# A change to a kernel

A Trainium2 kernel in raw Bass. Each change is traced through the code before it is run; then its result is given, and at the end why.

## The inputs

From the reference program:

~~~python
D_MODEL = 1024
BATCH = 1
SEQ = 512
DEPTH = 1
DEC_BATCH = 8
DEC_SEQ = 1
PAST_LEN = 2048
PAGE_SIZE = 128
DA_HEADS = D_MODEL // 256
DA_QK = 64
DA_V = 2 * DA_QK
DA_QCOLS = DA_HEADS * 2 * DA_QK
DA_COLS = 2 * DA_QCOLS + DA_HEADS * DA_V
DA_SCALE = DA_QK ** -0.5
RW_DIM = D_MODEL // 2
RW_HEAD = 64
RW_HEADS = RW_DIM // RW_HEAD
RW_W_LORA = 64
RW_A_LORA = 64
RW_G_LORA = 128
RW_PROJ = 3 * RW_DIM + RW_W_LORA + RW_A_LORA + RW_G_LORA
RW_GN_EPS = 64e-5
IN_COLS = DA_COLS + RW_PROJ
MIX_WIDTH = DA_HEADS * DA_V + RW_DIM
D_FF = ((8 * D_MODEL // 3 + 127) // 128) * 128
ROPE_THETA = 10000.0
QBLOCK = 128
ALPHA = (2 * DEPTH) ** 0.25
BETA = (8 * DEPTH) ** -0.25
LN_EPS = 1e-5
NEG = -1e30
kernel_name = 'hymba_diffattn_rwkv7_macaron_deepnorm_step'
~~~

The reference program's inputs, by name, type and shape:

~~~text
x_prompt: float32 [1, 512, 1024]
x_sample: float32 [8, 1, 1024]
cache_k: float32 [1, 160, 128, 4, 128]
cache_v: float32 [1, 160, 128, 4, 128]
state_wkv: float32 [1, 8, 8, 64, 64]
state_shift: float32 [1, 8, 1, 1792]
page_table: int32 [8, 16]
ffa_w_gu: float32 [1, 1024, 5632]
ffa_w_down: float32 [1, 2816, 1024]
ffb_w_gu: float32 [1, 1024, 5632]
ffb_w_down: float32 [1, 2816, 1024]
ln1_g: float32 [1, 1024]
ln1_b: float32 [1, 1024]
ln2_g: float32 [1, 1024]
ln2_b: float32 [1, 1024]
ln3_g: float32 [1, 1024]
ln3_b: float32 [1, 1024]
w_in: float32 [1, 1024, 3328]
w_out: float32 [1, 1024, 1024]
da_lq1: float32 [1, 64]
da_lk1: float32 [1, 64]
da_lq2: float32 [1, 64]
da_lk2: float32 [1, 64]
da_subln_g: float32 [1, 128]
rw_mu: float32 [1, 1792]
rw_w0: float32 [1, 512]
rw_w2: float32 [1, 64, 512]
rw_a0: float32 [1, 512]
rw_a2: float32 [1, 64, 512]
rw_g2: float32 [1, 128, 512]
rw_k_k: float32 [1, 512]
rw_k_a: float32 [1, 512]
rw_r_k: float32 [1, 8, 64]
rw_lnx_g: float32 [1, 512]
rw_lnx_b: float32 [1, 512]
~~~

## The kernel

This version passes the check below. Parts that the changes do not touch are left out, as marked.

~~~python
import math
import numpy as np
import concourse.bass as bass
from concourse import mybir
from contextlib import ExitStack
P = 128
# ... lines 7 to 12 stand in the diff
DA_HEADS, DA_QK = 4, 64
RW_DIM, RW_PROJ = 512, 1792
RC = RW_PROJ // P
IN_CHUNKS = 3 * DA_HEADS + RC
PAST, PAGE = 2048, 128
PAGES = PAST // PAGE
POOL = 160
ALPHA = 2 ** 0.25
LN_EPS = 1e-5
GN_EPS = 64e-5
LAM_INIT = 0.8 - 0.6 * math.exp(-0.0)
SCALE = DA_QK ** -0.5
NEG = -1e30
CH = 64
NCH = SEQ // CH
LEVELS = (1, 2, 4, 8, 16, 32)
# ... lines 29 to 42 left out
GROUP, RING_GROUPS = 4, 2
QUARTERS = PAGES // GROUP
class Product:
    def __init__(self, body, times, before=None):
        self.body, self.times = body, times
        self.block0 = before.block0 + before.times * len(before.body) if before else 0
        used = [0] * 4
        for _, _, sets, begins, _ in body:
            for s in sets:
                used[s] += begins
        self.used = used
        self.used0 = [a + before.times * b for a, b in zip(before.used0, before.used)] if before else [0] * 4
        self.slabs = 2 * len(body)
    def block(self, i, b):
        return i * len(self.body) + (self.block0 + b)
    def raw_slot(self, b):
        return (self.block0 + b) % 2
    def raw_count(self, i, b):
        return i * (8 * len(self.body)) + 16 * ((self.block0 + b) // 2 + 1)
    def slab(self, i, k):
        return i * self.slabs + (2 * self.block0 + k)
    def slot(self, k):
        return (2 * self.block0 + k) % 4
    def set_uses(self, i, k):
        s = self.body[k // 2][2][k % 2]
        begun = sum(blk[3] for blk in self.body[:k // 2 + 1] if s in blk[2])
        return i * self.used[s] + (self.used0[s] + begun - 1)
PAIR_BODY = [(0, DC, (0, 1), True, True), (0, DC, (2, 3), True, True)]
DOWN_BODY = [(sum(DOWN_K[:r]), DOWN_K[r], sets, r == 0, r == 3) for sets in ((0, 1), (2, 3)) for r in range(4)]
def wait_from_one(eng, sem, value):
    if not isinstance(value, int) or value > 0:
        eng.wait_ge(sem, value)
def layer(nc, x_in, gu_a, down_a, w_in, w_out, gu_b, down_b, consts, vecs, lams, lora, g2,
          cache_k, cache_v, pages, state_in, shift_in,
          y_out, k_out, v_out, wkv_out, shift_out, wkv_s_out):
    f32, f32r, i32 = mybir.dt.float32, mybir.dt.float32r, mybir.dt.int32
    ALU, ACT, AX = mybir.AluOpType, mybir.ActivationFunctionType, mybir.AxisListType
    up_a = Product(PAIR_BODY, FC // 2)
    dn_a = Product(DOWN_BODY, 2, up_a)
    inp = Product(PAIR_BODY, 6, dn_a)
    inp_tail = Product(PAIR_BODY[:1], 1, inp)
    outp = Product(PAIR_BODY, 2, inp_tail)
    up_b = Product(PAIR_BODY, FC // 2, outp)
    dn_b = Product(DOWN_BODY, 2, up_b)
    hi_dram = nc.dram_tensor("trunk_hi", (P, DC, TOK), f32, kind="Internal").ap()
    lo_dram = nc.dram_tensor("trunk_lo", (P, DC, TOK), f32, kind="Internal").ap()
    ctx = ExitStack()
    with ctx:
        def sb(name, shape, dt=f32, to=ctx):
            return to.enter_context(nc.sbuf_tensor(name, shape, dt))
        def sem(name):
# ... lines 94 to 101 stand in the diff
        trunk.close()
        mixing = ExitStack()
        U = sb("head_tiles", [P, 11, TOK], f32, mixing)
        BD = [sb(f"blocks_{n}", [P, NCH, P], f32, mixing) for n in "abkrv"]
        TT, MT, RBT, RKT, PP, PT, YY, EE = (
            sb(n, [P, NCH, P], f32, mixing)
            for n in ("t_turned", "m_turned", "rb_turned", "rk_turned", "inverse", "inverse_turned", "level_y", "level_e"))
        TK = {n: sb(f"tokens_{c}", [P, NCH, P], f32, mixing) for n, c in ((1, "b"), (2, "k"), (4, "v"))}
        LAST = sb("last_state", [P, P], f32, mixing)
        mixing.close()
        region = sb("first_region", [P, 4 * (11 * TOK + (5 + 8 + 3) * NCH * P + P)], mybir.dt.uint8)
        Y = sb("y_sum", [P, DC, TOK])
        SCR = sb("scratch", [P, 6, TOK])
        VEC = sb("feature_vectors", [P, NVEC])
        MEAN = sb("mean_weights", [P, P])
# ... lines 117 to 128 stand in the diff
        PG = [sb(f"cache_pages{n}", [P, GROUP, 512]) for n in range(RING_GROUPS)]
        XWA = sb("decay_rate_inputs", [P, TOK])
        XSG = sb("gate_inputs", [P, TOK])
        LORA, LG2 = sb("lora_w2_a2", [P, P]), sb("lora_g2", [P, P])
        LAMV, LAM = sb("lambda_vectors", [P, 256]), sb("lambda", [P, 8])
        SHIFT = sb("shift_rows", [P, RC, DEC])
        ID2 = sb("stacked_identity", [P, 64])
        TABLE = sb("page_ids", [1, DEC * PAGES], i32)
        SM = sb("decode_small", [P, 16])
        QZ = sb("query_columns", [P, DA_HEADS, DEC, 32])
        WZ = QZ[:, :, :, :].rearrange("p h b c -> p (h b c)").rearrange("p (n c) -> p n c", c=64)
        CW = sb("weight_columns", [P, 64])
        SM8 = sb("own_values", [P, 32])
        WO, ZERO = sb("own_weights", [P, 64]), sb("zeros", [P, P])
        SMP = sb("prompt_small", [P, 8])
        PV, PVS, GAIN = sb("pair_vectors", [P, 10]), sb("pair_vectors_s", [P, 10]), sb("gains", [P, NCH])
        sems = {}
        def g(name):
            if name not in sems:
                sems[name] = sem(name)
            return sems[name]
        raw_ready = [sem(f"raw_ready{n}") for n in range(2)]
        split_hi, split_lo, slab_used = sem("split_hi"), sem("split_lo"), sem("slab_used")
        acc_free = [sem(f"acc_free{n}") for n in range(4)]
        tables_in, consts_set = sem("tables_in"), sem("consts_set")
        x_loaded = [sem(f"x_loaded{n}") for n in range(DC // 2)]
        x_hi, x_ready = sem("x_hi_done"), sem("x_ready")
        gated, hidden, h_hi, h_ready = sem("gated"), sem("hidden"), sem("h_hi"), sem("h_ready")
        y_ready, y_part = sem("y_ready"), sem("y_part")
        mean_done, centered, squared, var_done, std_done, rstd_done, scaled = (
# ... lines 159 to 164 stand in the diff
            return acc[s][:, :, 0:HALF]
        def load_weights(sp, pr, i, src):
            for b, (k0, nk, _, _, _) in enumerate(pr.body):
                wait_from_one(sp, split_lo, 2 * (pr.block(i, b) - 1))
                slot = pr.raw_slot(b)
                sp.dma_start(RAW[slot][:, 0:nk, :], src(i, b)).then_inc(raw_ready[slot], 16)
        def split_high(act, pr, i, k):
            b = k // 2
            nk, slot = pr.body[b][1], pr.raw_slot(b)
            act.wait_ge(raw_ready[slot], pr.raw_count(i, b))
            wait_from_one(act, slab_used, pr.slab(i, k) - 3)
            nc.scalar.activation(WH[pr.slot(k)][:, 0:nk, :], RAW[slot][:, 0:nk, P * (k % 2):P * (k % 2) + P],
                                 ACT.Copy).then_inc(split_hi, 1)
        def split_low(dve, pr, i, k):
            b = k // 2
            nk, slot = pr.body[b][1], pr.raw_slot(b)
# ... lines 181 to 187 stand in the diff
                pe.wait_ge(split_lo, pr.slab(i, k) + 1)
                if begins:
                    wait_from_one(pe, acc_free[s], pr.set_uses(i, k))
                tiles = order if order and k == 0 else list(range(nk))
# ... lines 192 to 213 stand in the diff
        def gate_up_vector(dve, pr, u, i, split, drain):
# ... lines 215 to 236 stand in the diff
                                           op1=ALU.add).then_inc(y_ready, 1)
        def down_tensor(pe, pr, u):
# ... lines 239 to 249 stand in the diff
                    split_low(dve, pr, i, k)
                    for e, c in ((6, 0), (7, 1), (14, 2), (15, 3)):
                        if k == min(e + 4, pr.slabs - 1):
                            residual(dve, pr, i, e, i * 4 + c, 2 * ALPHA)
        def norm_tensor(pe, n):
            pe.wait_ge(y_ready, DC * n + 6)
            pe.wait_ge(g("chunks_summed"), (DC - 2) * (n + 1))
            for a in range(2):
                nc.tensor.matmul(acc[0][:, a, 0:HALF], MEAN[:, :], SCR[:, 5, HALF * a:HALF * a + HALF],
                                 start=True, stop=False)
            pe.wait_ge(y_ready, DC * n + DC)
            for a in range(2):
                mm = nc.tensor.matmul(acc[0][:, a, 0:HALF], MEAN[:, :], Y[:, DC - 1, HALF * a:HALF * a + HALF],
                                      start=False, stop=True)
            mm.then_inc(mean_done, 1)
            for c in range(DC):
                pe.wait_ge(squared, DC * n + c + 1)
                for a in range(2):
                    mm = nc.tensor.matmul(acc[1][:, a, 0:HALF], MEAN[:, :],
                                          SCR[:, 2 + c % 2, HALF * a:HALF * a + HALF],
                                          start=c == 0, stop=c == DC - 1)
                mm.then_inc(var_done, 1)
        def norm_pool(pool, n):
            if n:
                pool.wait_ge(mean_done, n)
            for c in range(1, DC - 1):
# ... lines 276 to 278 left out
                pool.tensor_tensor(SCR[:, 5, :], Y[:, 0, :] if c == 1 else SCR[:, 5, :], Y[:, c, :], ALU.add)\
                    .then_inc(g("chunks_summed"), 1)
        def norm_scalar(act, n, following=None, out=None):
            if following:
                for k in range(4):
                    split_high(act, following, 0, k)
            for c in range(DC):
# ... lines 286 to 288 left out
                nc.scalar.activation(SCR[:, 2 + c % 2, :], Y[:, c, :], ACT.Square).then_inc(squared, 1)
            act.wait_ge(var_done, DC * n + DC)
            nc.scalar.activation(halves(SCR[:, 4, :]), accv(1), ACT.Sqrt, bias=EPS[:, n:n + 1]).then_inc(std_done, 1)
            for c in range(DC):
                act.wait_ge(scaled, DC * n + c + 1)
                bias = VEC[:, V_LN + (2 * n + 1) * DC + c:V_LN + (2 * n + 1) * DC + c + 1]
                if out is None:
                    nc.scalar.activation(XH[:, c, :], Y[:, c, :], ACT.Identity, bias=bias).then_inc(x_hi, 1)
                else:
                    nc.scalar.activation(Y[:, c, :], Y[:, c, :], ACT.Identity, bias=bias).then_inc(x_hi, 1)
        def norm_vector(dve, n, following=None, last=False):
            if following:
                for k in range(4):
                    split_low(dve, following, 0, k)
            dve.wait_ge(mean_done, n + 1)
            for c in range(DC):
                nc.vector.tensor_tensor(halves(Y[:, c, :]), halves(Y[:, c, :]), accv(0),
                                        ALU.subtract).then_inc(centered, 1)
            dve.wait_ge(std_done, n + 1)
            nc.vector.reciprocal(SCR[:, 5, :], SCR[:, 4, :]).then_inc(rstd_done, 1)
            dve.wait_ge(rstd_done, n + 1)
            for c in range(DC):
                g = V_LN + 2 * n * DC + c
                nc.vector.scalar_tensor_tensor(out=Y[:, c, :], in0=Y[:, c, :], scalar=VEC[:, g:g + 1],
                                               in1=SCR[:, 5, :], op0=ALU.mult, op1=ALU.mult).then_inc(scaled, 1)
                if not last and c >= 1:
                    low_part(dve, n, c - 1)
            if not last:
                low_part(dve, n, DC - 1)
        def low_part(dve, n, c):
            b = V_LN + (2 * n + 1) * DC + c
            dve.wait_ge(x_hi, DC * (n + 1) + c + 1)
            nc.vector.scalar_tensor_tensor(out=XL[:, c, :], in0=Y[:, c, :], scalar=VEC[:, b:b + 1],
# ... lines 322 to 330 stand in the diff
                for k in range(4):
                    if split:
                        split_high(act, inp, i, k)
                    if drain:
                        to_projected(act, inp, i - 1, k, (i - 1) * 4 + k)
            with act.Fori(1, inp.times) as i:
                step(i, True, True)
            for k in range(4):
                if k < 2:
                    split_high(act, inp_tail, 0, k)
                to_projected(act, inp, inp.times - 1, k, 4 * (inp.times - 1) + k)
            for k in range(2):
                to_projected(act, inp_tail, 0, k, 4 * inp.times + k)
        def gate_up(step, eng, pr, u):
            step(eng, pr, u, 1, True, True)
            with eng.Fori(2, pr.times) as i:
# ... lines 347 to 355 stand in the diff
            for s in range(4):
                eng.wait_ge(acc_free[s], outp.used0[s])
        def const(c, n=P):
            return CONST[:, c:c + n]
        def bank(n):
            return acc[n // 2][:, n % 2, :]
        def shift(dve, chain, out, c, last, mu):
            tmp, cur = SCR[:, 5, :], pj(c)
            nc.vector.tensor_tensor(tmp[:, 1:SEQ], cur[:, 0:SEQ - 1], cur[:, 1:SEQ], ALU.subtract)
            nc.vector.tensor_scalar(tmp[:, 0:1], cur[:, 0:1], -1.0, None, ALU.mult)
            chain(nc.vector.tensor_tensor(tmp[:, SEQ:TOK], last, cur[:, SEQ:TOK], ALU.subtract))
            return nc.vector.scalar_tensor_tensor(out=out, in0=tmp, scalar=mu, in1=cur, op0=ALU.mult, op1=ALU.add)
        class Chain:
            def __init__(self, eng, sem, turn=0, per_turn=0, before=0):
                self.eng, self.sem, self.turn, self.per_turn, self.n, self.before = eng, sem, turn, per_turn, 0, before
            def __call__(self, ins):
                self.n += 1
                ins.then_inc(self.sem, 1)
                self.eng.wait_ge(self.sem, self.turn * self.per_turn + (self.before + self.n))
            def end(self):
                assert self.n == self.per_turn, (self.sem.name, self.n)
        def prelude_tensor(pe):
            projected(pe)
            pe.wait_ge(g("consts_in"), 16)
            for c in range(2 * DA_HEADS):
                if c >= 4:
                    pe.wait_ge(g("rope_sin"), c - 3)
                for a in range(2):
                    mm = nc.tensor.matmul(acc[c % 4][:, a, 0:HALF], const(C_SWAP), PROJ[:, c, HALF * a:HALF * a + HALF],
# ... lines 385 to 387 left out
        def prelude_pool(pool):
# ... lines 389 to 391 left out
            for c in range(2 * DA_HEADS):
                if c >= 2:
                    pool.wait_ge(g("roped"), c - 1)
                pool.tensor_tensor(SCR[:, 2 + c % 2, :], PROJ[:, c, :], COS, ALU.mult).then_inc(g("rope_cos"), 1)
        def prelude_vector(dve):
# ... lines 397 to 404 left out
            nc.vector.tensor_tensor(ID2[:, :], const(C_ID, 64), const(C_ID + 64, 64), ALU.add)
            for c in range(2 * DA_HEADS):
                dve.wait_ge(g("rope_swapped"), c + 1)
                nc.vector.tensor_tensor(halves(SCR[:, c % 2, :]), accv(c % 4), halves(SIN),
# ... lines 409 to 411 left out
                nc.vector.tensor_tensor(PROJ[:, c, :], SCR[:, c % 2, :], SCR[:, 2 + c % 2, :], ALU.add)\
# ... lines 413 to 415 left out
            chain(nc.vector.tensor_scalar(LAM[:, 4:5], LAM[:, 0:1], -LAM_INIT, None, ALU.add))
# ... lines 417 to 429 left out
        LOGITS = Y[:, :, :].rearrange("p (x c) n -> p x c n", x=2)[:, :, 2:4, 0:SEQ]
        def logits(q):
            return LOGITS[:, q // 2, q % 2, :]
        def decode_loads(sp):
            def page(pid, cache, dst, slot):
                sp.dma_start(dst, cache[bass.ds(pid, 1), :, :].rearrange("a p n -> (a p) n")).then_inc(g(f"pages_in{slot}"), 16)
            for k in range(N_GROUPS):
                slot = k % RING_GROUPS
                if k >= RING_GROUPS:
                    sp.wait_ge(g("pages_used"), k - RING_GROUPS + 1)
                for n in range(GROUP):
                    at = k % DEC * PAGES + k // DEC * GROUP + n
                    pid = sp.value_load(TABLE[0:1, at:at + 1], min_val=0, max_val=POOL - 1)
                    page(pid, cache_k, PG[slot][:, n, :], slot)
            for k in range(N_GROUPS):
                slot = k % RING_GROUPS
                sp.wait_ge(g("pages_used"), N_GROUPS + k - RING_GROUPS + 1)
                for n in range(GROUP):
                    at = (2 * n + k % 2) * PAGES + k // 2
                    pid = sp.value_load(TABLE[0:1, at:at + 1], min_val=0, max_val=POOL - 1)
                    page(pid, cache_v, PG[slot][:, n, :], slot)
        def pages_there(pe, k):
            pe.wait_ge(g(f"pages_in{k % RING_GROUPS}"), 16 * GROUP * (k // RING_GROUPS + 1))
        def decode_query_vector(dve):
            dve.wait_ge(g("roped"), 4)
            dve.wait_ge(g("query_cleared"), 1)
            for m in range(2):
                rows = slice(64 * m, 64 * m + 64)
                for h in range(DA_HEADS):
                    nc.vector.tensor_copy(QZ[rows, h, :, :].rearrange("p b c -> p (b c)")[:, m:m + 34 * 7 + 1:34].unsqueeze(2),
                                          PROJ[rows, h, SEQ:TOK].unsqueeze(2)).then_inc(g("query_set"), 1)
        def decode_own_tensor(pe):
            pe.wait_ge(g("query_set"), 8)
            pe.wait_ge(g("roped"), 8)
            for h in range(DA_HEADS):
                for b in range(DEC):
                    mm = nc.tensor.matmul(bank(D_BANK)[32 * h:32 * h + 32, 0:1], QZ[:, h, b, :], PROJ[:, 4 + h, SEQ + b:SEQ + b + 1],
                                          start=b == 0, stop=b == DEC - 1)
            mm.then_inc(g("own_logits"), 1)
        def decode_own_scalar(act):
            act.wait_ge(g("own_logits"), 1)
            nc.scalar.activation(SM[:, 6:7], bank(D_BANK)[:, 0:1], ACT.Copy).then_inc(g("logits_out"), 1)
# ... lines 472 to 481 left out
        def decode_logits_scalar(act, q):
            act.wait_ge(g("pages_used"), DEC * (q + 1))
            nc.scalar.activation(logits(q), bank(D_BANK), ACT.Copy).then_inc(g("logits_out"), 1)
        def decode_max_vector(dve):
# ... lines 486 to 492 left out
            chain(nc.vector.tensor_tensor(SM[:, 2:3], SM[:, 2:3], SM[:, 7:8], ALU.add))
            chain(nc.vector.reciprocal(SM[:, 3:4], SM[:, 2:3]))
            chain(nc.vector.tensor_scalar(SM[:, 4:5], const(C_SIGN + 1, 1), LAM[:, 4:5], const(C_SIGN, 1), ALU.mult, ALU.add))
# ... lines 496 to 516 left out
        def decode_weights_scalar(act):
            for r in range(2):
                act.wait_ge(g("weights_turned"), r + 1)
                nc.scalar.activation(WZ[:, 8 * r:8 * r + 8, :].rearrange("p n c -> p (n c)"), bank(D_BANK), ACT.Copy)\
                    .then_inc(g("weights_out"), 1)
            act.wait_ge(g("own_spread"), 1)
            nc.scalar.activation(WO[:, :], bank(D_BANK)[:, 0:64], ACT.Copy, scale=float(D_MODEL)).then_inc(g("own_out"), 1)
# ... lines 524 to 532 left out
        OV = SCR[:, 1, 0:SEQ]
        def decode_picked_scalar(act):
            act.wait_ge(g("pages_used"), 2 * N_GROUPS)
            nc.scalar.activation(OV, bank(D_BANK), ACT.Copy).then_inc(g("d_values"), 1)
# ... lines 537 to 542 left out
        def decode_out_vector(dve):
# ... lines 544 to 546 left out
            new = PROJ[:, 8:12, SEQ:TOK].rearrange("p h (j s) -> p h j s", s=2)
# ... lines 548 to 552 left out
            nc.vector.tensor_tensor(Y[:, 0:4, SEQ:TOK], SM8[:, :].rearrange("p (h b) -> p h b", b=DEC),
                                    bank(D_BANK)[:, 0:32].rearrange("p (h b) -> p h b", b=DEC), ALU.add).then_inc(g("d_out"), 1)
# ... lines 555 to 557 left out
        AT = SCR[:, 1:5, 0:SEQ]
        QT_TILES = SEQ // P
        ATT_BANK = 6
        def attention_begin_scalar(act, i):
# ... lines 562 to 564 left out
            nc.scalar.activation(QS, pj(i)[:, 0:SEQ], ACT.Copy)
            nc.scalar.activation(KSB, pj(i + 4)[:, 0:SEQ], ACT.Copy)
            act.wait_ge(g("bonus"), i + 1)
            nc.scalar.activation(VSB, pj(i + 8)[:, 0:SEQ], ACT.Copy).then_inc(g("head_copied"), 1)
        def attention_v_scalar(act, i):
            act.wait_ge(g("v_turned"), i + 1)
            nc.scalar.activation(VT, bank(ATT_BANK), ACT.Copy).then_inc(g("vt_copied"), 1)
# ... lines 572 to 609 left out
        def attention_turn_scalar(act, i, qt):
            act.wait_ge(g("aw_turned"), i * 4 + (qt + 1))
            nc.scalar.activation(AT[:, 0:qt + 1, P * qt:P * qt + P],
                                 bank(ATT_BANK)[:, 0:P * (qt + 1)].rearrange("p (k q) -> p k q", q=P),
                                 ACT.Copy).then_inc(g("at_copied"), 1)
        def attention_out_scalar(act, i):
            act.wait_ge(g("pv_done"), i + 1)
            nc.scalar.activation(Y[:, bass.ds(i, 1), 0:SEQ].rearrange("p a n -> p (a n)"), bank(ATT_BANK), ACT.Copy)\
# ... lines 618 to 624 left out
        def attention_weights_vector(dve, i, qt, chain):
# ... lines 626 to 632 left out
            nc.vector.scalar_tensor_tensor(out=AW[:, 0:w], in0=PR[1][:, 0:w], scalar=SMP[:, 7:8], in1=AW[:, 0:w],
                                           op0=ALU.mult, op1=ALU.add).then_inc(g("weights_p"), 1)
        XR, XK, XV, LW, AG, GG, KK, K2, BB, BO, T1 = (U[:, n, :] for n in range(11))
        CUM, DD, E1, E2, E3, OT = (SCR[:, n, :] for n in (0, 1, 2, 3, 4, 0))
# ... lines 637 to 642 left out
        for n in LEVELS[1:]:
            JOBS += [(("Y", n, q), "s") for q in range(2)]
# ... lines 645 to 650 left out
        RING = [name for name, _ in JOBS]
        RING_BANKS = 4
        RING_INDEX = {name: n for n, name in enumerate(RING)}
        READER = dict(JOBS)
        READS = {}
        for e in "vs":
            for n, name in enumerate(x for x in RING if READER[x] == e):
# ... lines 658 to 661 left out
        def ring_free(pe, i, name):
            n = RING_INDEX[name]
            if n >= RING_BANKS:
                last = RING[n - RING_BANKS]
                pe.wait_ge(g("bank_read_" + READER[last]), taken(i, last))
        def ring_full(pe, mm, name):
            mm.then_inc(g("bank_full"), 1)
        def full(eng, i, name):
            eng.wait_ge(g("bank_full"), i * len(RING) + (RING_INDEX[name] + 1))
        def take(eng, i, name):
            full(eng, i, name)
# ... lines 673 to 683 left out
        def features_vector(dve, i, chain):
            chain(nc.vector.tensor_copy(PV[:, :], VEC[:, bass.ds(i * 10 + V_PAIR, 10)]))
            w0, a0, kk, ka, rk, lg, lb, mr, mk, mv = (PV[:, n:n + 1] for n in range(10))
            for n, (x, mu) in enumerate(((XK, mk), (XV, mv), (XR, mr))):
                c = (4, 8, 0)[n]
                last = SHIFT[:, bass.ds(i + c, 1), :].rearrange("p a n -> p (a n)")
                ins = shift(dve, chain, x, i + (12 + c), last, mu)
# ... lines 691 to 694 left out
            chain(nc.vector.tensor_tensor_scan(CUM[:, 0:SEQ], const(C_KEEP, SEQ), LW[:, 0:SEQ], 0.0,
                                               ALU.mult, ALU.add))
# ... lines 697 to 720 left out
            nc.vector.tensor_tensor(halves(BO), accv(0), halves(XV), ALU.mult).then_inc(g("bonus"), 1)
# ... lines 722 to 731 left out
        def features_scalar(act, i):
            nc.scalar.activation(PVS[:, :], VEC[:, bass.ds(i * 10 + V_PAIR, 10)], ACT.Copy).then_inc(g("pair_vectors"), 1)
# ... lines 734 to 736 left out
            nc.scalar.activation(halves(AG), accv(1), ACT.Sigmoid, bias=PVS[:, 1:2]).then_inc(g("gates"), 1)
            nc.scalar.activation(halves(GG), accv(2), ACT.Copy).then_inc(g("g_ready"), 1)
            act.wait_ge(g("shifted"), i * 3 + 1)
            nc.scalar.activation(KK, XK, ACT.Copy, scale=PVS[:, 2:3]).then_inc(g("kk_scaled"), 1)
# ... lines 741 to 748 left out
            nc.scalar.activation(halves(T1), accv(0), ACT.Sqrt).then_inc(g("kk_norm"), 1)
# ... lines 750 to 854 left out
            mm = nc.tensor.matmul(ring_bank(("S", n))[:, 0:P], PP[:, n, :], BD[A_][:, n, :], start=True, stop=True)
# ... lines 856 to 888 left out
        def chain_vector(dve, i, n):
# ... lines 890 to 893 left out
            nc.vector.scalar_tensor_tensor(out=out, in0=src, scalar=GAIN[:, n:n + 1], in1=BD[K_][:, n, :],
                                           op0=ALU.mult, op1=ALU.add).then_inc(g("bank_read_v"), 1)
# ... lines 896 to 902 left out
        def copy_out_scalar(act, i, name, out, scale=1.0):
            src = blocks(take(act, i, name))
            nc.scalar.activation(out, src, ACT.Copy, scale=scale).then_inc(g("bank_read_s"), 1)
# ... lines 906 to 914 left out
        def solve_scalar(act, i, part):
            for q in range(2):
# ... lines 917 to 919 left out
                if part == 1:
                    full(act, i, ("ZT", LEVELS[-1], q))
                    copy_out_scalar(act, i, ("UV", q), quad(YY, q), -1.0)
                if part == 2:
                    act.wait_ge(g("level_masked"), i * 10 + 10)
                    copy_out_scalar(act, i, ("W", q), quad(TT, q))
                if part == 3:
                    full(act, i, ("UV", q))
                    copy_out_scalar(act, i, ("U", q), quad(MT, q))
                if part == 4:
                    src = blocks(take(act, i, ("D", q)))
                    for c in range(4):
                        n = 4 * q + c
                        ins = nc.scalar.activation(BD[K_][:, n, :], src[:, c, :], ACT.Copy, scale=GAIN[:, n:n + 1])
                    ins.then_inc(g("bank_read_s"), 1)
        def level_pool(pool, i, l):
            for q in range(2):
                if l == 0:
                    was_taken(pool, i, ("TT", q))
                else:
                    full(pool, i, ("Y", LEVELS[l], q))
# ... lines 941 to 947 left out
        def step_vector(dve, i, chain, part):
            s3 = lambda t: t.rearrange("p (b v) -> p b v", v=64)
            SS, PD, VB = SCR[:, 1, 0:SEQ], SCR[:, 2, 0:SEQ], SCR[:, 3, 0:SEQ]
            unit = ID2[:, :].unsqueeze(1).broadcast_to([P, DEC, 64])
            def per_key(x):
                return x[:, SEQ:TOK].unsqueeze(2).broadcast_to([P, DEC, 64])
            if part == 0:
                dve.wait_ge(g("state_in"), i * 16 + 16)
                nc.vector.tensor_tensor(s3(PD), s3(SS), per_key(KK), ALU.mult).then_inc(g("step_terms"), 1)
            if part == 1:
                nc.vector.tensor_tensor(s3(VB), unit, per_key(XV), ALU.mult).then_inc(g("step_terms"), 1)
            if part == 2:
                dve.wait_ge(g("decay_d"), i + 1)
                chain(nc.vector.tensor_tensor(s3(SS), s3(SS), per_key(T1), ALU.mult))
            if part == 3:
# ... lines 963 to 966 left out
            if part == 4:
# ... lines 968 to 970 left out
                nc.vector.tensor_tensor(SS, SS, VB, ALU.add).then_inc(g("step_state"), 1)
            if part == 5:
                dve.wait_ge(g("step_state"), i + 1)
                nc.vector.tensor_tensor(s3(PD), s3(SS), per_key(XR), ALU.mult).then_inc(g("step_read"), 1)
            if part == 6:
                dve.wait_ge(g("step_sums"), i * 3 + 3)
                chain(nc.vector.tensor_tensor(s3(VB), s3(bank(6)), unit, ALU.mult))
                nc.vector.reduce_sum(OT[:, SEQ:TOK], s3(VB), AX.X).then_inc(g("o_ready"), 1)
        def step_tensor(pe, i, part):
            PD, VB = SCR[:, 2, 0:SEQ], SCR[:, 3, 0:SEQ]
            if part == 0:
                pe.wait_ge(g("step_terms"), i * 2 + 1)
                pe.wait_ge(g("head_out"), i + 1)
            if part == 1:
                pe.wait_ge(g("step_terms"), i * 2 + 2)
                pe.wait_ge(g("step_taken"), i * 2 + 1)
            if part == 2:
                pe.wait_ge(g("step_read"), i + 1)
            nc.tensor.matmul(bank(6), const(C_HEAD), VB if part == 1 else PD, start=True, stop=True)\
                .then_inc(g("step_sums"), 1)
        def step_scalar(act, i):
            act.wait_ge(g("pv_done"), i + 1)
            act.dma_start(SCR[:, 1, 0:SEQ], state_in[bass.ds(i, 1), :, :].rearrange("a p n -> (a p) n"))\
                .then_inc(g("state_in"), 16)
            nc.scalar.activation(T1[:, SEQ:TOK], LW[:, SEQ:TOK], ACT.Exp).then_inc(g("decay_d"), 1)
        def output_vector(dve, i, chain):
            dve.wait_ge(g("gn_mean"), i + 1)
            chain(nc.vector.scalar_tensor_tensor(out=halves(OT), in0=accv(0), scalar=-1.0 / 64, in1=halves(OT),
                                                 op0=ALU.mult, op1=ALU.add))
# ... lines 1000 to 1003 left out
            chain(nc.vector.tensor_scalar(OT, OT, PV[:, 5:6], PV[:, 6:7], ALU.mult, ALU.add))
            chain(nc.vector.tensor_tensor(OT, OT, BO, ALU.add))
            nc.vector.tensor_tensor(Y[:, bass.ds(i + 4, 1), :].rearrange("p a n -> p (a n)"), OT, GG,
                                    ALU.mult).then_inc(g("pair_out"), 1)
        def output_tensor(pe, i, part):
            if part == 1:
                pe.wait_ge(g("gn_squared"), i + 1)
                for a in range(2):
                    mm = nc.tensor.matmul(acc[1][:, a, 0:HALF], const(C_HEAD), T1[:, HALF * a:HALF * a + HALF],
# ... lines 1013 to 1019 left out
            for a in range(2):
                mm = nc.tensor.matmul(acc[0][:, a, 0:HALF], const(C_HEAD), OT[:, HALF * a:HALF * a + HALF], start=True, stop=True)
            mm.then_inc(g("gn_mean"), 1)
        def output_scalar(act, i):
            act.wait_ge(g("gn_var"), i + 1)
            nc.scalar.activation(halves(T1), accv(1), ACT.Sqrt, bias=EPS[:, 3:4], scale=1.0 / 64).then_inc(g("gn_std"), 1)
# ... lines 1026 to 1075 left out
        def turn_scalar(act, i):
# ... lines 1077 to 1107 left out
            act.dma_start(wkv_s_out[i, :, :], SCR[:, 1, 0:SEQ]).then_inc(g("states_out"), 16)
# ... lines 1109 to 1136 left out
        MIX_ORDER = list(range(DA_HEADS, DC)) + list(range(DA_HEADS))
        def mixed_scalar(act):
            act.wait_ge(stored, 3 * 16)
            act.wait_ge(g("d_out"), 1)
            for c in range(DA_HEADS):
                nc.scalar.activation(SCR[:, c, :], Y[:, c, :], ACT.Square).then_inc(g("m_squared"), 1)
            for c in range(DA_HEADS, DC):
                nc.scalar.activation(MH[:, c, :], Y[:, c, :], ACT.Copy).then_inc(g("mix_hi"), 1)
            split_high(act, outp, 0, 0)
            for c in range(DA_HEADS):
                act.wait_ge(g("m_summed"), c + 1)
                nc.scalar.activation(halves(SCR[:, c, :]), accv(c), ACT.Sqrt, bias=EPS[:, 4:5],
                                     scale=float(D_MODEL // P)).then_inc(g("m_std"), 1)
            for c in range(DA_HEADS):
                act.wait_ge(g("m_scaled"), c + 1)
                nc.scalar.activation(MH[:, c, :], Y[:, c, :], ACT.Copy).then_inc(g("mix_hi"), 1)
        def mixed_tensor(pe):
            for c in range(DA_HEADS):
                pe.wait_ge(g("m_squared"), c + 1)
                for a in range(2):
                    mm = nc.tensor.matmul(acc[c][:, a, 0:HALF], MEAN[:, :], SCR[:, c, HALF * a:HALF * a + HALF],
                                          start=True, stop=True)
                mm.then_inc(g("m_summed"), 1)
        def mixed_vector(dve):
            chain = Chain(dve, g("dve_mixed"))
            chain(nc.vector.tensor_scalar(VEC[:, V_SUB:V_SUB + 1], VEC[:, V_SUB:V_SUB + 1], 1.0 - LAM_INIT, None, ALU.mult))
            for n, c in enumerate(MIX_ORDER):
                if c < DA_HEADS:
                    dve.wait_ge(g("m_std"), c + 1)
                    chain(nc.vector.reciprocal(SCR[:, c, :], SCR[:, c, :]))
                    nc.vector.scalar_tensor_tensor(out=Y[:, c, :], in0=Y[:, c, :], scalar=VEC[:, V_SUB:V_SUB + 1],
                                                   in1=SCR[:, c, :], op0=ALU.mult, op1=ALU.mult).then_inc(g("m_scaled"), 1)
                dve.wait_ge(g("mix_hi"), n + 1)
                nc.vector.tensor_tensor(ML[:, c, :], Y[:, c, :], MH[:, c, :].bitcast(f32), ALU.subtract)\
                    .then_inc(g("mix_ready"), 1)
                if n == DC - DA_HEADS - 1:
                    split_low(dve, outp, 0, 0)
        block = ctx.enter_context(nc.Block())
        @block.sync
        def _(sp):
            def stream(pr, src):
                load_weights(sp, pr, 0, lambda i, b: src(0, b))
                if pr.times > 1:
                    with sp.Fori(1, pr.times) as i:
                        load_weights(sp, pr, i, src)
            def by_pair(w):
                return lambda i, b: w[bass.ds(i * 2 + b, 1), :, :].rearrange("a p (k n) -> p (a k) n", n=2 * P)
            def down(w):
                def src(i, b):
                    k0, nk = DOWN_BODY[b][:2]
                    return w[bass.ds(i * 2 + b // 4, 1), :, k0 * 2 * P:(k0 + nk) * 2 * P]\
                        .rearrange("a p (k n) -> p (a k) n", n=2 * P)
                return src
            stream(up_a, by_pair(gu_a))
            stream(dn_a, down(down_a))
            stream(inp, by_pair(w_in))
            stream(inp_tail, lambda i, b: w_in[12, :, :].rearrange("p (k n) -> p k n", n=2 * P))
            sp.wait_ge(slab_used, 2 * inp.block0)
# ... lines 1195 to 1198 left out
            sp.wait_ge(x_ready, 2 * DC)
            sp.dma_start(Y[:, 6:8, :], consts[:, NCONST:NCONST + 2 * TOK].rearrange("p (a n) -> p a n", n=TOK))\
                .then_inc(g("small_in"), 16)
            projected(sp)
            sp.dma_start(hi_dram, XH[:, :, :].bitcast(f32)).then_inc(g("spilled"), 16)
            sp.dma_start(lo_dram, XL[:, :, :].bitcast(f32)).then_inc(g("spilled"), 16)
            sp.dma_start(v_out, PROJ[:, 8:12, :]).then_inc(stored, 16)
            sp.dma_start(shift_out, PROJ[:, 12:IN_CHUNKS, SEQ - 1:TOK]).then_inc(stored, 16)
# ... lines 1207 to 1209 left out
            sp.dma_start(k_out, PROJ[:, 4:8, :]).then_inc(stored, 16)
            sp.wait_ge(g("pair_out"), DA_HEADS)
            sp.wait_ge(g("d_out"), 1)
            stream(outp, by_pair(w_out))
            sp.dma_start(XH[:, :, :].bitcast(f32), hi_dram).then_inc(g("restored"), 16)
            sp.dma_start(XL[:, :, :].bitcast(f32), lo_dram).then_inc(g("restored"), 16)
            sp.wait_ge(stored, 3 * 16)
            stream(up_b, by_pair(gu_b))
            stream(dn_b, down(down_b))
            for c in range(DC):
                sp.wait_ge(x_hi, 3 * DC + c + 1)
                sp.dma_start(y_out[:, c, :], Y[:, c, :]).then_inc(stored, 16)
            sp.wait_ge(stored, 16 * (3 + DC))
        @block.gpsimd
        def _(pool):
            pool.memset(MEAN[:, :], 1.0 / D_MODEL).then_inc(consts_set, 1)
            for n, e in enumerate((4 * LN_EPS, LN_EPS, 4 * LN_EPS, GN_EPS, LN_EPS)):
# ... lines 1227 to 1239 left out
        def _(act):
            for n in range(DC // 2):
                act.dma_start(Y[:, 2 * n:2 * n + 2, :], x_in[:, 2 * n:2 * n + 2, :]).then_inc(x_loaded[n], 16)
            act.dma_start(VEC[:, :], vecs).then_inc(tables_in, 16)
            act.wait_ge(consts_set, 6)
            split_high(act, up_a, 0, 0)
            for c in range(DC):
                act.wait_ge(x_loaded[c // 2], 16)
                nc.scalar.activation(XH[:, c, :], Y[:, c, :], ACT.Copy).then_inc(x_hi, 1)
            act.wait_ge(tables_in, 16)
            for k in range(1, 4):
                split_high(act, up_a, 0, k)
            gate_up(gate_up_scalar, act, up_a, 0)
            down_scalar(act, dn_a)
            norm_scalar(act, 0, inp)
            input_scalar(act)
            prelude_scalar(act)
            act.wait_ge(g("spilled"), 32)
            for i in range(DA_HEADS):
                turn_scalar(act, i)
            decode_picked_scalar(act)
# ... lines 1261 to 1268 stand in the diff
            norm_scalar(act, 2, out=True)
        @block.vector
        def _(dve):
            split_low(dve, up_a, 0, 0)
            for c in range(DC):
                dve.wait_ge(x_hi, c + 1)
                nc.vector.tensor_tensor(XL[:, c, :], Y[:, c, :], XH[:, c, :].bitcast(f32),
                                        ALU.subtract).then_inc(x_ready, 1)
            dve.wait_ge(tables_in, 16)
            for k in range(1, 4):
                split_low(dve, up_a, 0, k)
            gate_up(gate_up_vector, dve, up_a, 0)
            down_vector(dve, dn_a)
            norm_vector(dve, 0, inp)
# ... lines 1283 to 1290 stand in the diff
            for i in range(DA_HEADS):
                turn_vector(dve, i)
            decode_out_vector(dve)
            mixed_vector(dve)
            for k in range(1, 4):
                split_low(dve, outp, 0, k)
            dve.wait_ge(g("restored"), 32)
            for i in range(2):
                for k in range(4):
                    residual(dve, outp, i, k, 4 * i + k, ALPHA)
                    if i == 0:
                        split_low(dve, outp, 1, k)
            norm_vector(dve, 1, up_b)
            gate_up(gate_up_vector, dve, up_b, 1)
            down_vector(dve, dn_b)
            norm_vector(dve, 2, last=True)
        @block.tensor
        def _(pe):
            pe.wait_ge(consts_set, 6)
# ... lines 1310 to 1319 stand in the diff
                turn_tensor(pe, i)
# ... lines 1321 to 1328 stand in the diff
            norm_tensor(pe, 2)
def constants():
    a = np.arange(P)
    t, s = a[None, :], a[:, None]
    head = t // CH == s // CH
    b, h = np.arange(64) // 8, np.arange(64) % 8
    rows = (s // 32 == h % 4) & (s % 32 // 2 == b) & (h // 4 == b % 2) & (s % 32 < 16)
    b, h = np.arange(32) % 8, np.arange(32) // 8
    pick = (s // 32 == b // 2) & (s % 32 == 4 * (b % 2) + h)
    sign = np.concatenate([s % 2 == 0, s % 2 == 1], 1)
    out = [t == s,
           (t // 64 == s // 64) & ((t % 64 + 32) % 64 == s % 64),
           np.where(s < t, NEG, 0.0),
           head & (s < t), head & (s <= t), head,
           (s % 2 == 1) & (t == s - 1)]
# ... lines 1344 to 1353 left out
def kernel(**a):
# ... lines 1355 to 1358 left out
    x = np.concatenate([a["x_prompt"][0], a["x_sample"][:, 0]], 0).T.reshape(DC, P, TOK).transpose(1, 0, 2)
    def by_pair(w):
        return w[0].reshape(DC, P, -1, 2 * P).transpose(2, 1, 0, 3).reshape(-1, P, DC * 2 * P)
    def gate_up(w):
        return w[0].reshape(DC, P, 2, FC // 2, 2 * P).transpose(3, 2, 1, 0, 4).reshape(FC, P, DC * 2 * P)
    def down(w):
        return w[0].reshape(FC, P, DC // 2, 2 * P).transpose(2, 1, 0, 3).reshape(DC // 2, P, FC * 2 * P)
# ... lines 1366 to 1384 left out
    outs = {"y": (P, DC, TOK), "k": (P, 4, TOK), "v": (P, 4, TOK), "wkv": (4, P, P),
            "shift_rows": (P, RC, TOK - SEQ + 1), "wkv_decode": (4, P, DEC * 64)}
# ... lines 1387 to 1401 left out
~~~

## The check

Each version is built for the chip and then run in the instruction-level simulator with its race detector on. The run must end, and the outputs must be finite and agree with the reference within bounds. A version can fail by a data race, a semaphore race, a deadlock, NaN or inf, wrong values, a read of memory that it has not written, or a refusal by the build. The simulator fills memory that was never written with NaN and refuses most reads of bytes that still belong to an earlier tile. The race detector takes semaphore waits and drains, with what follows from them, as order. Queue order serves between TensorE's matmuls and transposes, except in the row-tile case below; on another engine it does not order a compute instruction's write after an earlier compute instruction's read, whatever the distance. It also counts as data races, when nothing orders them, two engines on one PSUM bank and 32-partition quadrant, reads included; two matmuls from different row tiles of one tiling mode into one bank and quadrant; and two Pool instructions in which different Q7 cores both read or both write the same 16 partitions, the cores being counted from each operand's start partition. A wait on an engine's compute instruction covers its earlier compute instructions. Most reads of SBUF or PSUM bytes last written under another tensor's name are refused, padding included.

## Change 1, to the kernel above

~~~diff
--- before.py
+++ after.py
@@ -7,6 +7,7 @@
 D_MODEL, SEQ, DEC = 1024, 512, 8
 TOK = SEQ + DEC
 HALF = TOK // 2
+FRONT = TOK - 256
 DC = D_MODEL // P
 D_FF = 2816
 FC = D_FF // P
@@ -94,8 +95,8 @@
             return ctx.enter_context(nc.semaphore(name))
         acc = [ctx.enter_context(nc.psum_tensor(f"acc{n}", [P, 2, 512], f32)) for n in range(4)]
         trunk = ExitStack()
-        XH = sb("x_hi", [P, DC, TOK], f32r, trunk)
-        XL = sb("x_lo", [P, DC, TOK], f32r, trunk)
+        XX = sb("x_parts", [P, 2, DC, TOK], f32r, trunk)
+        XH, XL = XX[:, 0, :, :], XX[:, 1, :, :]
         RAW = [sb(f"weights_raw{n}", [P, DC, 2 * P], f32, trunk) for n in range(2)]
         WH = [sb(f"weights_hi{n}", [P, DC, P], f32r, trunk) for n in range(4)]
         WL = [sb(f"weights_lo{n}", [P, DC, P], f32r, trunk) for n in range(4)]
@@ -117,12 +118,12 @@
         EPS = sb("epsilons", [P, 5])
         COS, SIN = Y[:, 6, :], Y[:, 7, :]
         ffn = ExitStack()
-        HH = sb("hidden_hi", [P, FC, TOK], f32r, ffn)
-        HL = sb("hidden_lo", [P, FC, TOK], f32r, ffn)
+        HX = sb("hidden_parts", [P, 2, FC, TOK], f32r, ffn)
+        HH, HL = HX[:, 0, :, :], HX[:, 1, :, :]
         ffn.close()
         mixed = ExitStack()
-        MH = sb("mixed_hi", [P, DC, TOK], f32r, mixed)
-        ML = sb("mixed_lo", [P, DC, TOK], f32r, mixed)
+        MX = sb("mixed_parts", [P, 2, DC, TOK], f32r, mixed)
+        MH, ML = MX[:, 0, :, :], MX[:, 1, :, :]
         mixed.close()
         PROJ = sb("projected", [P, IN_CHUNKS, TOK])
         CONST = sb("constants", [P, NCONST])
@@ -159,6 +160,22 @@
             sem(n) for n in ("mean_done", "centered", "squared", "var_done", "std_done", "rstd_done", "scaled"))
         stored = sem("stored")
         proj_ready = sem("proj_ready")
+        low_copied = [sem(f"low_copied{n}") for n in range(4)]
+        front_joined = [sem(f"front_joined{n}") for n in range(4)]
+        def joined(s):
+            return acc[s][:, :, :].rearrange("p a n -> p (a n)")[:, 512 - FRONT:512 - FRONT + TOK]
+        LOWS = [SCR[:, 4 + n // 2, 256 * (n % 2):256 * (n % 2) + 256] for n in range(4)]
+        def low_front(act, pr, i, k):
+            s = pr.body[k // 2][2][k % 2]
+            act.wait_ge(slab_used, pr.slab(i, k) + 1)
+            wait_from_one(act, front_joined[s], pr.set_uses(i, k))
+            nc.scalar.activation(LOWS[s], acc[s][:, 1, 256:512], ACT.Copy).then_inc(low_copied[s], 1)
+        def join(dve, pr, i, k):
+            s = pr.body[k // 2][2][k % 2]
+            dve.wait_ge(low_copied[s], pr.set_uses(i, k) + 1)
+            nc.vector.tensor_tensor(acc[s][:, 1, 0:256], acc[s][:, 1, 0:256], LOWS[s], ALU.add).then_inc(front_joined[s], 1)
+        def was_joined(eng, pr, i, k):
+            eng.wait_ge(front_joined[pr.body[k // 2][2][k % 2]], pr.set_uses(i, k) + 1)
         def halves(t):
             return t.rearrange("p (a n) -> p a n", a=2)
         def accv(s):
@@ -181,7 +198,7 @@
             dve.wait_ge(split_hi, pr.slab(i, k) + 1)
             nc.vector.tensor_tensor(WL[pr.slot(k)][:, 0:nk, :], RAW[slot][:, 0:nk, P * (k % 2):P * (k % 2) + P],
                                     WH[pr.slot(k)][:, 0:nk, :].bitcast(f32), ALU.subtract).then_inc(split_lo, 1)
-        def multiply(pe, pr, i, hi, lo, ready=None, order=None):
+        def multiply(pe, pr, i, x, ready=None, order=None):
             for k in range(pr.slabs):
                 k0, nk, sets, begins, ends = pr.body[k // 2]
                 s, slot = sets[k % 2], pr.slot(k)
@@ -192,22 +209,23 @@
                 for t in tiles:
                     if ready and k == 0:
                         pe.wait_ge(ready[0], ready[1] + tiles.index(t) + 1)
-                    for n, (w, x) in enumerate(((WH, hi), (WH, lo), (WL, hi))):
-                        for a in range(2):
-                            mm = nc.tensor.matmul(acc[s][:, a, 0:HALF], w[slot][:, t, :],
-                                                  x[:, k0 + t, HALF * a:HALF * a + HALF],
-                                                  start=begins and t == tiles[0] and n == 0,
-                                                  stop=ends and t == tiles[-1] and n == 2)
+                    first, last = begins and t == tiles[0], ends and t == tiles[-1]
+                    nc.tensor.matmul(acc[s][:, 1, :], WH[slot][:, t, :], x[:, :, k0 + t, FRONT:TOK], start=first, stop=False)
+                    for n, (w, part) in enumerate(((WH, 0), (WH, 1), (WL, 0))):
+                        nc.tensor.matmul(acc[s][:, 0, 512 - FRONT:512], w[slot][:, t, :], x[:, part, k0 + t, 0:FRONT], start=first and n == 0, stop=last and n == 2)
+                    mm = nc.tensor.matmul(acc[s][:, 1, 256:512], WL[slot][:, t, :], x[:, 0, k0 + t, FRONT:TOK], start=False, stop=last)
                 mm.then_inc(slab_used, 1)
         def gate_up_scalar(act, pr, u, i, split, drain):
             for k in range(4):
                 if split:
                     split_high(act, pr, i, k)
                 if drain and k < 2:
-                    act.wait_ge(slab_used, pr.slab(i - 1, k) + 1)
+                    low_front(act, pr, i - 1, k)
+                    was_joined(act, pr, i - 1, k)
                     wait_from_one(act, hidden, 2 * (i - 2) + k + 1 + u * FC)
-                    nc.scalar.activation(halves(SCR[:, k, :]), accv(k), ACT.Silu).then_inc(acc_free[k], 1)
+                    nc.scalar.activation(SCR[:, k, :], joined(k), ACT.Silu).then_inc(acc_free[k], 1)
                 if drain and k >= 2:
+                    low_front(act, pr, i - 1, k)
                     act.wait_ge(hidden, 2 * (i - 1) + k - 1 + u * FC)
                     nc.scalar.activation(HH[:, bass.ds(2 * (i - 1) + k - 2, 1), :], SCR[:, k:k + 1, :],
                                          ACT.Copy).then_inc(h_hi, 1)
@@ -215,22 +233,25 @@
             for k in range(4):
                 if split:
                     split_low(dve, pr, i, k)
+                if drain:
+                    join(dve, pr, i - 1, k)
                 if drain and k >= 2:
                     c = 2 * (i - 1) + k - 2
                     dve.wait_ge(acc_free[k - 2], pr.set_uses(i - 1, k - 2) + 1)
-                    dve.wait_ge(slab_used, pr.slab(i - 1, k) + 1)
-                    dve.tensor_tensor(halves(SCR[:, k, :]), halves(SCR[:, k - 2, :]), accv(k),
+                    was_joined(dve, pr, i - 1, k)
+                    dve.tensor_tensor(SCR[:, k, :], SCR[:, k - 2, :], joined(k),
                                       ALU.mult).then_inc(hidden, 1)
                     dve.wait_ge(h_hi, c + 1 + u * FC)
                     dve.tensor_tensor(HL[:, bass.ds(c, 1), :], SCR[:, k:k + 1, :],
                                       HH[:, bass.ds(c, 1), :].bitcast(f32), ALU.subtract).then_inc(acc_free[k], 1)
         def residual(dve, pr, i, k, c, coef):
             s = pr.body[k // 2][2][k % 2]
-            dve.wait_ge(slab_used, pr.slab(i, k) + 1)
-            chunk = halves(Y[:, bass.ds(c, 1), :].rearrange("p a n -> p (a n)"))
-            xh = halves(XH[:, bass.ds(c, 1), :].rearrange("p a n -> p (a n)").bitcast(f32))
-            xl = halves(XL[:, bass.ds(c, 1), :].rearrange("p a n -> p (a n)").bitcast(f32))
-            nc.vector.scalar_tensor_tensor(out=chunk, in0=xh, scalar=coef, in1=accv(s), op0=ALU.mult,
+            join(dve, pr, i, k)
+            was_joined(dve, pr, i, k)
+            chunk = Y[:, bass.ds(c, 1), :].rearrange("p a n -> p (a n)")
+            xh = XH[:, bass.ds(c, 1), :].rearrange("p a n -> p (a n)").bitcast(f32)
+            xl = XL[:, bass.ds(c, 1), :].rearrange("p a n -> p (a n)").bitcast(f32)
+            nc.vector.scalar_tensor_tensor(out=chunk, in0=xh, scalar=coef, in1=joined(s), op0=ALU.mult,
                                            op1=ALU.add).then_inc(acc_free[s], 1)
             dve.wait_ge(acc_free[s], pr.set_uses(i, k) + 1)
             nc.vector.scalar_tensor_tensor(out=chunk, in0=xl, scalar=coef, in1=chunk, op0=ALU.mult,
@@ -239,11 +260,14 @@
             for s in (2, 3):
                 pe.wait_ge(acc_free[s], pr.used0[s])
             with pe.Fori(0, pr.times) as i:
-                multiply(pe, pr, i, HH, HL)
+                multiply(pe, pr, i, HX)
         def down_scalar(act, pr):
             with act.Fori(0, pr.times) as i:
                 for k in range(pr.slabs):
                     split_high(act, pr, i, k)
+                    for e in (6, 7, 14, 15):
+                        if k == min(e + 4, pr.slabs - 1):
+                            low_front(act, pr, i, e)
         def down_vector(dve, pr):
             with dve.Fori(0, pr.times) as i:
                 for k in range(pr.slabs):
@@ -322,9 +346,10 @@
                                            in1=XH[:, c, :].bitcast(f32), op0=ALU.add,
                                            op1=ALU.subtract).then_inc(x_ready, 1)
         def to_projected(act, pr, i, k, c):
-            act.wait_ge(slab_used, pr.slab(i, k) + 1)
-            nc.scalar.activation(halves(PROJ[:, bass.ds(c, 1), :].rearrange("p a n -> p (a n)")),
-                                 accv(pr.body[k // 2][2][k % 2]), ACT.Copy)\
+            low_front(act, pr, i, k)
+            was_joined(act, pr, i, k)
+            nc.scalar.activation(PROJ[:, bass.ds(c, 1), :].rearrange("p a n -> p (a n)"),
+                                 joined(pr.body[k // 2][2][k % 2]), ACT.Copy)\
                 .then_inc(acc_free[pr.body[k // 2][2][k % 2]], 1)
         def input_scalar(act):
             def step(i, split, drain):
@@ -347,9 +372,9 @@
                 step(eng, pr, u, i, True, True)
             step(eng, pr, u, pr.times, False, True)
         def gate_up_tensor(pe, pr, n):
-            multiply(pe, pr, 0, XH, XL, (x_ready, DC * n))
+            multiply(pe, pr, 0, XX, (x_ready, DC * n))
             with pe.Fori(1, pr.times) as i:
-                multiply(pe, pr, i, XH, XL)
+                multiply(pe, pr, i, XX)
         def pj(c):
             return PROJ[:, bass.ds(c, 1), :].rearrange("p a n -> p (a n)")
         def projected(eng):
@@ -1261,8 +1286,11 @@
             mixed_scalar(act)
             for k in range(1, 4):
                 split_high(act, outp, 0, k)
-            for k in range(4):
-                split_high(act, outp, 1, k)
+            for i in range(2):
+                for k in range(4):
+                    low_front(act, outp, i, k)
+                    if i == 0:
+                        split_high(act, outp, 1, k)
             norm_scalar(act, 1, up_b)
             gate_up(gate_up_scalar, act, up_b, 1)
             down_scalar(act, dn_b)
@@ -1283,8 +1311,13 @@
             with dve.Fori(1, inp.times) as i:
                 for k in range(4):
                     split_low(dve, inp, i, k)
+                    join(dve, inp, i - 1, k)
+            for k in range(4):
+                if k < 2:
+                    split_low(dve, inp_tail, 0, k)
+                join(dve, inp, inp.times - 1, k)
             for k in range(2):
-                split_low(dve, inp_tail, 0, k)
+                join(dve, inp_tail, 0, k)
             prelude_vector(dve)
             dve.wait_ge(g("spilled"), 32)
             dve.wait_ge(g("blocks_cleared"), 5)
@@ -1310,10 +1343,10 @@
             gate_up_tensor(pe, up_a, 0)
             down_tensor(pe, dn_a, 0)
             norm_tensor(pe, 0)
-            multiply(pe, inp, 0, XH, XL, (x_ready, DC))
+            multiply(pe, inp, 0, XX, (x_ready, DC))
             with pe.Fori(1, inp.times) as i:
-                multiply(pe, inp, i, XH, XL)
-            multiply(pe, inp_tail, 0, XH, XL)
+                multiply(pe, inp, i, XX)
+            multiply(pe, inp_tail, 0, XX)
             prelude_tensor(pe)
             pe.wait_ge(g("logits_out"), 1)
             for i in range(DA_HEADS):
@@ -1321,8 +1354,8 @@
             decode_picked_tensor(pe)
             mixed_tensor(pe)
             pe.wait_ge(g("m_std"), DA_HEADS)
-            multiply(pe, outp, 0, MH, ML, (g("mix_ready"), 0), MIX_ORDER)
-            multiply(pe, outp, 1, MH, ML)
+            multiply(pe, outp, 0, MX, (g("mix_ready"), 0), MIX_ORDER)
+            multiply(pe, outp, 1, MX)
             norm_tensor(pe, 1)
             gate_up_tensor(pe, up_b, 2)
             down_tensor(pe, dn_b, 1)
~~~

### Trace

1. The diff, in order.
- `FRONT = TOK - 256` is 264.
- XH/XL, HH/HL and MH/ML become halves of XX, HX and MX.
- New semaphores are `low_copied[0..3]` and `front_joined[0..3]`. New helpers are `joined`, `LOWS` (in SCR chunks 4 and 5), `low_front`, `join` and `was_joined`.
- `multiply` now uses one 512-column matmul, three of 264 columns and one of 256 columns per tile, over both banks of `acc[s]`.
- `gate_up_scalar` and `gate_up_vector` drain through low_front/join.
- `residual` joins first, and `down_scalar` adds low_front for e = 6, 7, 14, 15.
- `to_projected`, the inp loops, the outp loops and the callers of `multiply` follow.

2. Storage. XX holds 2*8*520 words, the same as XH plus XL. HX and MX likewise equal their pairs, so nothing grows. A view such as `XH[:, c, :]` still takes its partitions from dim 0. The moving operand `x[:, :, k0 + t, FRONT:TOK]` is [128, 2, 256] with outer step 4160 for XX and 11440 for HX. It supplies 512 moving columns, within the maximum.

3. PSUM layout. Bank 0 columns 248:512 receive tokens 0..263. Bank 1 columns 0:256 receive WH*hi for tokens 264..519, and columns 256:512 receive WH*lo plus WL*hi. Does a later start clear something live? Bank 1 is started only by the first wide matmul, and bank 0 only by n == 0 of the first tile; WL into 256:512 has start=False. Every matmul output stays in one bank. `joined` is flat columns 248:768, which are 264 columns of bank 0 and 256 of bank 1: 520 in token order. The sum is complete once 256:512 is added to 0:256. Bank 1 columns 0:256 get no matmul with stop set. The Trainium skill's PSUM page says the last-matmul flag has no observable effect on hardware, and the reads follow `slab_used`.

4. `join`: in0 and out are fp32 PSUM and in1 is SBUF, so there is one PSUM input on VectorE, which is legal. It waits for `low_copied[s] >= set_uses + 1`, which ScalarE raises after reading the same bank. ScalarE waited for `slab_used >= slab + 1`. PE returns to the set only after `acc_free`, raised after the joined read, so no bank conflict appears here.

5. Counts. up_a has 11 trips, with one join per set per trip. In dn_a, `begins` holds only at r == 0, so each set counts one use per i, with joins at e = 6, 7 and 14, 15. For i = 0 in dn_a, set_uses is 11 and `low_copied` must reach 12: the twelfth copy. inp gives six per set, inp_tail one for sets 0 and 1, and outp two per set. The waits agree with these.

6. Could the gate phase hang? At step 1, k = 0, ScalarE splits, copies LOWS[0] and waits for the join. VectorE does split_low(1,0), then join(0,0), whose copy exists. At k = 2 ScalarE copies LOWS[2] and waits for hidden 1; VectorE joins set 2, finds acc_free[0] = 1 and multiplies. Trip 5 repeats this with counts of 4 to 5, and the last drain uses i - 1 = 10. In down, both sides place e = 6 at k = 10, 7 at 11, and 14 and 15 at 15, after their splits. ScalarE issues both copies at k = 15 without needing VectorE's residuals of e = 14 and 15. The loops for inp, its tail and outp have matching orders too. No cycle forms.

7. LOWS reuse between ScalarE and VectorE: the next `low_front` waits `front_joined[s] >= set_uses`, so the old join has read the bytes. In gate-up, SCR[0..3] hold Silu and products, disjoint from chunks 4 and 5. In mixed, SCR[0..3] are used as well. Within this pair of engines the buffer is guarded.

8. Who else touches SCR 4 and 5 while LOWS is live? `LOWS[2]` is `SCR[:, 5, 0:256]` and `LOWS[3]` is `SCR[:, 5, 256:512]`. `norm_pool` does `pool.tensor_tensor(SCR[:, 5, :], Y[:, 0, :] if c == 1 else SCR[:, 5, :], Y[:, c, :], ALU.add)` for c = 1..6, so Pool writes and rereads the whole chunk. Its running sum lasts from c = 1 until norm_tensor's matmul reads it.

9. When does that happen against down? Residuals give Y chunks in order: trip 0 gives 0, 1 (e = 6, 7) and 2, 3 (e = 14, 15), and trip 1 gives 4..7. The three lines after the loop head are left out. A per-chunk wait on `y_ready` is what the layout suggests: the sum stops at chunk 6, and norm_tensor takes chunk 7 from Y by a separate matmul after its own `y_ready, DC * n + DC`. On such a wait, Pool writes SCR[5] at y_ready 2. `low_front` for e = 14 in trip 0 then writes LOWS[2], having waited only for `slab_used` and `front_joined[2]`. Neither semaphore involves Pool.

10. Would a later Pool wait close it? Suppose Pool starts only once chunk 6 is ready, at y_ready 7. The last residual's `join(dve, pr, 1, 15)` is issued after that increment and reads LOWS[3] in SCR[:, 5, 256:512]. Pool's write at y_ready 7 and this read have no semaphore between them. Among waits on `y_ready`, only a Pool wait for all eight chunks would order them, which nothing printed shows, and the split in norm_tensor argues against it. `chunks_summed` is awaited by PE in the printed lines, not by ScalarE or VectorE in down.

11. Consequences in value: a LOWS[2] copy in the middle of the sum replaces tokens 0..255 of the running sum with low partials, so the mean is damaged. Conversely, a Pool write between copy and join would corrupt the accumulator. These are finite. The same overlap recurs in outp with norm 1 and dn_b with norm 2. For norms 1 and 2 the `mean_done` wait only points to the previous norm.

12. Norm's own use of SCR[4] (Sqrt output) comes on ScalarE after var_done. That follows PE's last chunk wait, hence VectorE's last join. LOWS[0] and LOWS[1] are therefore finished before it.

13. Forecast: layout, operands, counts and progress hold. The first fault should be in the first down product, where ScalarE's copies into SCR[5], and VectorE's reads of them, are unordered with Pool's chunk sum. The race comes before any value comparison; wrong means would follow behind it. The remaining doubt is the omitted Pool wait.

Verdict before the run: it fails with a data race (chance of passing: 6 in 100).

### Result

The version failed with a data race.

~~~text
RaceCondition: Single-core race (core 0)
WRITE(scratch) without proper synchronization with prior op WRITE(scratch) which is Pool instruction #12, but this WRITE is only synchronized with Pool instructions through #10.
Prior Instruction I-3943 :  PL TensorTensor wait:S[y_ready]>=2 out=[dt.float32@scratch_set+2600:[[3120, 128], [1, 520]]] in=[dt.float32@y_sum_set:[[4160, 128], [1, 520]], dt.float32@y_sum_set+520:[[4160, 128], [1, 520]]] op=AluOpType.add  update:S[chunks_summed]++1
Current Instruction I-4438 : ACT Activation wait:S[front_joined2]>=R[Activation_tmp_4400] out=[dt.float32@scratch_set+2600:[[3120, 128], [1, 256]]] in=[dt.float32@acc2_set+768:[[1024, 128], [1, 256]], 0, 1, 0] func=ActivationFunctionType.Copy  update:S[low_copied2]++1
~~~

## Trying a fix

Steps 8 and 9 found it: Pool's `y_ready>=2` sum and the Activation copy from `acc2` to `LOWS[2]` both write scratch+2600, chunk 5; ordering reaches Pool #10, not #12. `LOWS` needs separate storage: the trunk has 1624 spare words under `first_region`, enough for 1024.

~~~diff
--- before.py
+++ after.py
@@ -101,4 +101,5 @@
         WH = [sb(f"weights_hi{n}", [P, DC, P], f32r, trunk) for n in range(4)]
         WL = [sb(f"weights_lo{n}", [P, DC, P], f32r, trunk) for n in range(4)]
+        LOW = sb("low_parts", [P, 4, 256], f32, trunk)
         trunk.close()
         mixing = ExitStack()
@@ -165,5 +166,5 @@
         def joined(s):
             return acc[s][:, :, :].rearrange("p a n -> p (a n)")[:, 512 - FRONT:512 - FRONT + TOK]
-        LOWS = [SCR[:, 4 + n // 2, 256 * (n % 2):256 * (n % 2) + 256] for n in range(4)]
+        LOWS = [LOW[:, n, :] for n in range(4)]
         def low_front(act, pr, i, k):
             s = pr.body[k // 2][2][k % 2]
~~~

All four buffers leave scratch, so neither Pool's sum nor the norm's writes meet them. The trunk grows to 21632 words, below the region's 22232. Left-out uses of those tiles, or a hidden later fault, remain the doubt. Chance of passing: 84 in 100.

The patched version passed the check.

It is a cure: it adds no wait, keeps the whole change, and spends 1024 of the spare words under the region. The patched version was not run on a chip.

## Why change 1 failed

Two engines' writes of the same bytes need an order, which the check takes from semaphore waits and drains. The message reports that this copy had none with the Pool add. Before the change the down product put no copy in that row, since `residual` read PSUM directly. A chip would be exposed as well (not run): the Trainium skill's big-picture page says engines run independently and unsynchronised access to the same memory is a real hazard.

The trace in hindsight. The forecast was right, and steps 8 and 9 decided it. Step 9 rested on left-out lines, guessing a per-chunk wait on `y_ready`; the message confirms a Pool add that waits for a count of 2. That makes step 10's case of a Pool starting only at `y_ready` 7 unneeded, and settles step 13's remaining doubt. The recurrences that step 11 names, outp with norm 1 and `dn_b` with norm 2, were not reported in the failing version, where the first race ended the run; the patched version has neither, since no buffer is left in scratch. The wrong means of step 11 were not shown either, since the race was reported first.

To carry over. When a change places temporaries in a shared scratch tile, check each row against every engine that uses it during each phase where the helper runs, including a Pool reduction that starts before the product has finished, and check that semaphore waits or drains, in one direction or the other, order that engine's accesses with the new reads and writes.
